# A change to a kernel

A Trainium2 kernel in raw Bass. Each change is traced through the code before it is run; then its result is given, and at the end why.

## The inputs

From the reference program:

~~~python
D_MODEL = 1024
BATCH = 1
SEQ = 512
DEPTH = 2
N_A_LAYERS = DEPTH // 2
N_B_LAYERS = DEPTH - N_A_LAYERS
CONV_WIDTH = 31
N_HEADS = 16
HEAD_DIM = D_MODEL // N_HEADS
D_FF = 4 * D_MODEL
D_PLE = 256
Q_BLOCK = 128
EPS = 1e-6
NEG_BIG = -1e30
DEPTH_2 = 1
LRU_WIDTH = 512
LRU_HEADS = 8
LRU_HEAD_DIM = LRU_WIDTH // LRU_HEADS
LRU_CONV = 4
LRU_C = 8.0
MOBA_HEADS = 8
MOBA_HEAD_DIM = 64
MOBA_WIDTH = MOBA_HEADS * MOBA_HEAD_DIM
MOBA_BLOCK = 256
MOBA_TOPK = 3
MOBA_Q_CHUNK = 16
MEM_LEN = 256
XATTN_HEADS = 4
XATTN_HEAD_DIM = 128
XATTN_WIDTH = XATTN_HEADS * XATTN_HEAD_DIM
N_BRANCH = 3
IN_COLS = 2 * LRU_WIDTH + 3 * MOBA_WIDTH + XATTN_WIDTH + N_BRANCH * D_MODEL
D_FF_2 = 3 * D_MODEL
FFN_CONV = 3
NORM_EPS = 1e-6
_drawn_inputs = setup_inputs
def setup_inputs(seed=0):
    out = dict(first_inputs(seed))
    for name, value in second_inputs(seed + 1).items():
        if name != "x":
            out[name + "_2"] = value
    return out
def setup_inputs(seed=0):
    import zlib
    import numpy as np
    out = dict(_drawn_inputs(seed))
    spreads = {}
    factors = {'mix_norm': 2.74,
     'conv_b_pw1': 5.219,
     'conv_b_dw': 2.767,
     'conv_ln_b': 5.596,
     'kv_norm': 4.45,
     'ple_norm': 8.0,
     'mix_norm_gain_2': 3.655,
     'lru_b_a_2': 29.157,
     'lru_b_x_2': 8.0,
     'mem_norm_gain_2': 8.0,
     'ffn_norm_gain_2': 10.471,
     'ffn_conv_b_2': 29.439,
     'final_norm_gain_2': 22.872,
     'lru_conv_b_2': 3.156}
    for name, (base, spread) in spreads.items():
        noise = np.random.default_rng([zlib.crc32(name.encode()), seed]).standard_normal(out[name].shape)
        drawn = base * np.exp(spread * noise) if base else spread * noise
        out[name] = __import__('jax').numpy.asarray(drawn.astype(out[name].dtype))
    for name, factor in factors.items():
        out[name] = (out[name] * factor).astype(out[name].dtype)
    return out
~~~

## The kernel

This version passes the check below. Parts that the changes do not touch are left out, as marked.

~~~python
from contextlib import ExitStack
import concourse.bass as bass
from concourse import mybir
F32 = mybir.dt.float32
F32R = mybir.dt.float32r
BF16 = mybir.dt.bfloat16
ALU = mybir.AluOpType
ACT = mybir.ActivationFunctionType
AX = mybir.AxisListType
P = 128
S = 512
D = 1024
# ... lines 13 to 72 left out
def build(nc, hbm, out):
# ... lines 74 to 135 left out
    with ExitStack() as ctx:
# ... lines 137 to 492 left out
        def _(pe):
# ... lines 494 to 528 left out
            def slabs_wide(at, x, group):
                bp = Pos(at["blk"] + 4 * group)
                for p in range(2):
# ... lines 532 to 534 left out
                    for t in range(QB):
                        b = bp.slot(4, t) if p else free_bank(bp, t)
                        for k in range(4 * p, 4 * p + 4):
                            X = slice(k % 4 * 256, k % 4 * 256 + 256)
# ... lines 539 to 663 left out
            for k in range(6):
                mean(k)
            slab_xs(Pos(memkv["slab"] + 4), Pos(memkv["blk"] + 4), M, 2)
            mean(6)
            mean(7).then_inc(mean_done, 1)
            def last_values(k0, k1, t=1):
                slab_xs(Pos(memkv["slab"] + 6), Pos(memkv["blk"] + 6), M, t + 1, first=t, k0=k0, k1=k1)
            last_values(0, 8, t=0)
            last_values(0, 2)
            for n, k in enumerate((0, 2, 4)):
                pe.wait_ge(cpair_done, n + 1)
                wide_columns(lsq[k], ms[:, 3], n == 0, False)
                last_values(n + 2, n + 3)
            pe.wait_ge(clast_done, 1)
            wide_columns(lsq[6], ms[:, 3], False, True).then_inc(cvar_done, 1)
            last_values(5, 8)
            spread(1, ln_diag, ms[:, 1])
            keep_busy(10, ms[:, 2], A)
            first_blocks(pw2, B, ln["split"], n=3)
            rest_of(pw2, B, 3, 8)
            def ffn_layer(l, X, H_):
                f = ffn[l]
                src = pw2 if l == 0 else wo
                gemm(f, X, ready=src["split"], hook=lambda: stat(src))
                with pe.Fori(0, 3) as i:
                    for s in range(16):
                        down = s < 8
                        slab_ws(Pos(f["slab"] + 8 + s, 16, i), Pos(f["blk"] + 8 + s, 16, i),
                                H_ if down else X, ready=Pos(f["split"], 8, i) if s == 0 else None)
                for s in range(8):
                    slab_ws(Pos(f["slab"] + 56 + s), Pos(f["blk"] + 56 + s), H_, ready=Pos(f["split"] + 24) if s == 0 else None)
                gemm(gate[l], X, ready=f["split"] + 32, hook=lambda: stat(f))
            ffn_layer(0, A, B)
            def kv_stats():
                stat(gate[0])
                col_stats()
            first_blocks(gq, B, gate[0]["split"], hook=kv_stats)
            rest_of(gq, B, 2, 8)
            pe.wait_ge(lo_done, kvsplit["split"] + 8)
            pe.wait_ge(wf_split, 1)
            for k in range(8):
                for part in (a_hi, a_lo):
                    m = pe.matmul(ms[0:64, 2, :], wf_parts[:, k], part[:, k], start=(k == 0 and part is a_hi), stop=(k == 7), skip_group_check=True)
            m.then_inc(f_stat, 1)
            gemm(gk, A)
            for group in range(2):
                slabs_wide(gv, A, group)
            def head_attention(at, n, queries, keys, values, before):
                t0, N = at["step"], 4 * n
                def S_(i):
                    j, qb = i // 4, ROW_TILE[i % 4]
                    w, bank = (qb + 1) * P, (ms, gp)[i % 2]
                    if i == 1:
                        for c in range(2):
                            wait_evac(pe, before, c)
                    if i >= 2:
                        pe.wait_ge(biased, t0 + 2 * i - 2)
                    for hh in range(2):
                        r = slice(64 * hh, 64 * hh + 64)
                        pe.matmul(bank[:, hh, 0:w], queries[r, j, qb * P:qb * P + P], keys[r, j, 0:w], start=True, stop=False)
                    for hh in range(2):
                        pe.matmul(bank[:, hh, qb * P:w], identb[:], tri[:], start=False, stop=True).then_inc(scored, 1)
                def T_(i):
                    for hh in range(2):
                        s = 2 * i + hh
                        pe.wait_ge(weighted, at["weighted"] + s + 1)
                        if i:
                            pe.wait_ge(pt_copied, at["pt"] + s - 1)
                        for kb in range(ROW_TILE[i % 4] + 1):
                            m = pe.transpose(ms[:, 2 + hh, kb * P:kb * P + P], prob_of[2 * ROW_TILE[i % 4] + hh][:, kb * P:kb * P + P], ident[:])
                        m.then_inc(transposed, 1)
                def V_(i):
                    j, qb = i // 4, ROW_TILE[i % 4]
                    pe.wait_ge(pt_copied, at["pt"] + 2 * i + 2)
                    if i % 4 == 0 and j >= 2:
                        pe.wait_ge(lo_done, at["split"] + j - 1)
                    for kb in range(qb + 1):
                        for hh in range(2):
                            c = j * P + 64 * hh
                            m = pe.matmul(gp[64 * hh:64 * hh + 64, 2 + j % 2, qb * P:qb * P + P], values[:, kb, c:c + 64],
# ... lines 744 to 756 stand in the diff
            def c_stats():
                pe.wait_ge(acc_done, gate[1]["acc"] + 7)
                columns(acc_sq, ms[:, 1])
                pe.wait_ge(fin_acc, 7)
                columns(acc_fin, ms[:, 1, QB:]).then_inc(col_stat, 1)
            first_blocks(gqx, A, fin["split"], n=3, hook=c_stats, hook_k=6)
            spread(2, fin_diag, ms[:, 0])
            rest_of(gqx, A, 3, 4)
            spread(3, var_diag, ms[:, 2])
            def memory_attention():
                at, N = xat, 16
                t0 = at["step"]
                def S_(i):
                    j, t = divmod(i, 4)
                    if t == 0:
                        wait_evac(pe, Pos(gqx["blk"]), j)
                    if i >= 2:
                        pe.wait_ge(exped, t0 + i - 1)
                    pe.matmul(ms[:, i % 2, 0:MEM], qx[:, j, t * P:t * P + P], mk[:, j, :], start=True, stop=True).then_inc(scored, 1)
                def T_(i):
                    pe.wait_ge(weighted, at["weighted"] + i + 1)
                    if i >= 2:
                        pe.wait_ge(pt_copied, at["pt"] + i - 1)
                    for kb in range(2):
                        m = pe.transpose(ms[:, 2 + i % 2, kb * P:kb * P + P], prob[:, i % 4, kb * P:kb * P + P], ident[:])
                    m.then_inc(transposed, 1)
                def V_(i):
                    j, t = divmod(i, 4)
                    if t == 0 and j < 2:
                        wait_evac(pe, Pos(gqx["blk"]), 2 + j)
                    if t == 0 and j >= 2:
                        pe.wait_ge(lo_done, at["split"] + j - 1)
                    pe.wait_ge(pt_copied, at["pt"] + i + 1)
                    for kb in range(2):
                        m = pe.matmul(gp[:, 2 + j % 2, t * P:t * P + P], mv[:, kb, j * P:j * P + P],
                                      probT[i % 4][:, kb * P:kb * P + P], start=(kb == 0), stop=(kb == 1), skip_group_check=True)
                    m.then_inc(pv_done, 1)
                for i in range(N + 4):
                    if i < N:
                        S_(i)
                    if i in (1, N):
                        slab_ws(Pos(gxg["slab"] + i // N), Pos(gxg["blk"] + i // N), A)
                    if 3 <= i < N + 3:
                        T_(i - 3)
                    if i >= 4:
                        V_(i - 4)
            memory_attention()
            def lru_gates(j):
                if j == 0:
                    pe.wait_ge(wg_ready, 64)
                pe.wait_ge(xa_c, 4 * (j + 1))
                if j:
                    pe.wait_ge(l_act, 5 * j - 3)
                    pe.wait_ge(l_moved, 2 * j)
                for hh in range(2):
                    r = slice(64 * hh, 64 * hh + 64)
                    pe.matmul(ms[:, hh, :], wg[r, j], xc[r, j], start=True, stop=True).then_inc(l_gate, 1)
            def branch(n, k0, ysplit, kn, late=4):
                at = br[n]
                for half in range(2):
                    sl, bl = at["slab"] + 6 * half, at["blk"] + 8 * half
                    for s in range(4):
                        if s == late and not half:
                            pe.wait_ge(lo_done, ysplit + kn)
                        slab_ws(Pos(sl + s), Pos(bl + s), A)
                        if n == 2 and s == 1:
                            lru_gates(2 * half)
                    pe.wait_ge(lo_done, ysplit + kn)
                    for s in range(2):
                        slab_ws(Pos(sl + 4 + s), Pos(bl + 4 + 2 * s), B, k0=k0, kk=4)
                        if n == 2 and s == 0:
                            lru_gates(2 * half + 1)
            for c in range(2):
                pe.wait_ge(lo_done, xat["split"] + 3 + c)
                rest_of(gxg, A, 2 + c, 3 + c)
            rest_of(gxg, A, 4, 8)
            branch(2, 4, xat["split"], 4)
            gemm(gqm, A, n_slabs=4)
            gemm(gkm, A, n_slabs=4)
            slabs_wide(gvm, A, 0)
# ... lines 837 to 890 left out
        def _(act):
# ... lines 892 to 1080 left out
            def up_hi(pos, fu, H_, k):
                next_w(pos)
                act.wait_ge(full, fu.at(k + 1))
                act.activation(H_[0][:, k], U[:, k % 2], ACT.Copy).then_inc(hi_done, 1)
            def last_norm_parts(c):
                if c == 0:
                    act.wait_ge(fin_gain_done, 1)
                if c >= 3:
                    act.wait_ge(fin_acc, c - 2)
                dst = acc_fin[:] if c == 0 else U[:, c % 2]
                act.activation(dst, h[:, c], ACT.Square, scale=col("final1", c)).then_inc(fin_sq, 1)
                act.activation(a_hi[:, c], h[:, c], ACT.Copy, scale=fin_gain[:, c:c + 1]).then_inc(hi_done, 1)
            def ffn_layer(l, X, H_):
                f = ffn[l]
                fu = f["full"]
                acc_high(pw2 if l == 0 else wo)
                for k in range(8):
                    if k == 0:
                        finish_norm(pw2 if l == 0 else wo)
                    up_hi(Pos(f["slab"] + k), Pos(fu), H_, k)
                with act.Fori(0, 3) as i:
                    for s in range(8):
                        next_w(Pos(f["slab"] + 8 + s, 16, i))
                    for k in range(8):
                        up_hi(Pos(f["slab"] + 16 + k, 16, i), Pos(fu + 8, 8, i), H_, k)
                for k in range(8):
                    next_of(f, 56 + k)
                    prep(k, X, "ple%d" % l, f, lambda: wait_evac(act, Pos(f["blk"] + 56), k))
                g = gate[l]
                acc_high(f)
                for c in range(9):
                    if c < 8:
                        next_of(g, c)
                        if c == 0:
                            finish_norm(f)
                        wait_evac(act, Pos(g["blk"]), c)
                        act.activation(ms[:, 2 + c % 2], T[:, c % 2], ACT.Sigmoid).then_inc(sg_done, 1)
                    if c >= 1:
                        act.wait_ge(hg_done, g["hg"] + c)
                        if l == 0:
                            prep(c - 1, B, "mix1", g, lambda: None)
                        else:
                            square(c - 1, g)
                            last_norm_parts(c - 1)
            ffn_layer(0, A, B)
            act.wait_ge(blk_done, gate[0]["blk"] + 8)
            acc_high(gate[0])
            for s in range(8):
                next_of(gq, s)
                if s == 0:
                    finish_norm(gate[0])
                    finish_col(0)
                for k in range(2 * s, min(2 * s + 2, 8)):
                    act.activation(a_hi[:, k], h[:, k], ACT.Copy, scale=col("kv", k)).then_inc(hi_done, 1)
                if s == 4:
                    act.wait_ge(wf_ready, 16)
                    act.wait_ge(wf_zero, 1)
                    act.activation(wf_parts[:, :, 0:16], wf[:], ACT.Copy).then_inc(wf_hi_done, 1)
            for s in range(8):
                next_of(gk, s)
                if s == 0:
                    act.wait_ge(f_v, 2)
                    act.activation(T[0:16, 2], T[0:16, 1], ACT.Exp, scale=-1.0).then_inc(f_exp, 1)
            for s in range(4):
                next_of(gv, 2 * s)
                next_of(gv, 2 * s + 1)
            def head_attention(at, X, k0, n):
                t0, N = at["step"], 4 * n
                def E_(s):
                    w = (ROW_TILE[s // 2 % 4] + 1) * P
                    act.wait_ge(biased, t0 + s + 1)
                    p = prob_of[2 * ROW_TILE[s // 2 % 4] + s % 2][:, 0:w]
                    act.activation(p, p, ACT.Exp, scale=-1.0, bias=nmax[:, s % 8:s % 8 + 1], accum_out=rsum[:, s % 8:s % 8 + 1]
                                   ).then_inc(exped, 1)
                def C_(s):
                    w = (ROW_TILE[s // 2 % 4] + 1) * P
                    act.wait_ge(transposed, t0 + s + 1)
                    if s >= 4:
                        act.wait_ge(pv_done, at["pv"] + s // 2 - 1)
                    act.activation(probT[s % 4][:, 0:w], ms[:, 2 + s % 2, 0:w], ACT.Copy).then_inc(pt_copied, 1)
# ... lines 1161 to 1174 stand in the diff
            act.wait_ge(sp_chain, 1)
            act.activation(sp[:, 1], sp[:, 0], ACT.Exp, scale=-1.0).then_inc(sp_e, 1)
            ffn_layer(1, B, A)
            next_of(gqx, 0)
            act.wait_ge(col_var, 2)
            root_of(2, colv2[:], 2.0 ** 20)
            diagonal(2, fin_diag)
            act.activation(rcol[:], colv2[:], ACT.Sqrt).then_inc(col_done, 1)
            root_of(3, colv[:], 2.0 ** 20)
            diagonal(3, var_diag)
            for s in range(1, 4):
                next_of(gqx, s)
            def memory_attention():
                at, N = xat, 16
                t0 = at["step"]
                def E_(i):
                    r = i % 4
                    act.wait_ge(biased, t0 + i + 1)
                    act.activation(prob[:, r, 0:MEM], ms[:, i % 2, 0:MEM], ACT.Exp, bias=nmax[:, r:r + 1],
                                   accum_out=rsum[:, r:r + 1]).then_inc(exped, 1)
                def C_(i):
                    act.wait_ge(transposed, t0 + i + 1)
                    if i >= 4:
                        act.wait_ge(pv_done, at["pv"] + i - 3)
                    act.activation(probT[i % 4][:, 0:MEM], ms[:, 2 + i % 2, 0:MEM], ACT.Copy).then_inc(pt_copied, 1)
                def H_(j):
                    act.wait_ge(pv_done, at["pv"] + 4 * (j + 1))
                    act.activation(b_hi[:, 4 + j], gp[:, 2 + j % 2], ACT.Copy).then_inc(hi_done, 1)
                for i in range(N + 3):
                    if i >= 3:
                        C_(i - 3)
                    if i < N:
                        E_(i)
                    if i >= 8 and i % 4 == 0:
                        H_(i // 4 - 2)
                    if i in (9, 13):
                        next_of(gxg, i // 4 - 2)
                H_(3)
            memory_attention()
            def branch(n):
                at = br[n]
                for half in range(2):
                    bp = Pos(at["blk"] + 8 * half)
                    for s in range(6):
                        next_of(at, 6 * half + s)
                        if s < 4:
                            wait_evac(act, bp, s)
                            act.activation(T[:, s], T[:, s], ACT.Sigmoid).then_inc(sg_done, 1)
            for s in range(2, 8):
                next_of(gxg, s)
            for j in range(4):
                wait_evac(act, Pos(gxg["blk"] + 4), j)
                act.activation(ga[:, j], ga[:, j], ACT.Gelu_apprx_tanh).then_inc(gelu_done, 1)
            def lru_hi(j):
                act.wait_ge(l_y, j + 1)
                act.activation(b_hi[:, j], ms[:, 3], ACT.Copy).then_inc(hi_done, 1)
            def lru_act(j):
                if j:
                    act.wait_ge(l_chain, 7 * j)
                for hh in range(2):
                    r = slice(64 * hh, 64 * hh + 64)
                    act.wait_ge(l_gate, 2 * j + hh + 1)
                    act.activation(km[r, 0], ms[r, hh], ACT.Sigmoid, bias=col("lru_ba", j)[r]).then_inc(l_act, 1)
                act.wait_ge(l_moved, 2 * j + 2)
                act.activation(km[:, 1], km[:, 1], ACT.Sigmoid, bias=col("lru_bx", j)).then_inc(l_act, 1)
                act.wait_ge(l_act, 5 * j + 2)
                if j == 0:
                    act.wait_ge(sp_chain, SP_OPS)
                act.activation(km[:, 3], km[:, 0], ACT.Tanh, scale=sp[:, 7, j:j + 1]).then_inc(l_act, 1)
                act.wait_ge(l_act, 5 * j + 4)
                if j:
                    act.wait_ge(lo_done, lru["split"] + j)
                act.activation(ms[:, 3], km[:, 3], ACT.Sqrt).then_inc(l_act, 1)
            def gate_sigmoid(half, s):
                wait_evac(act, Pos(br[2]["blk"] + 8 * half), s)
                act.activation(T[:, s], T[:, s], ACT.Sigmoid).then_inc(sg_done, 1)
            for half in range(2):
                for s in range(2):
                    next_of(br[2], 6 * half + s)
                    if half and s == 0:
# ... lines 1255 to 1307 left out
            def half_square(n, s):
                X = token_half[n]
# ... lines 1310 to 1331 left out
        def _(v):
# ... lines 1333 to 1492 left out
            def up_block(bp, c, spl, H_, k):
# ... lines 1494 to 1496 left out
                if k >= 1:
                    low_hid(spl, H_, k - 1)
            def low_hid(spl, H_, k):
                v.wait_ge(hi_done, spl.at(k + 1))
                tt(H_[1][:, k], U[:, k % 2], f32(H_[0][:, k]), ALU.subtract).then_inc(lo_done, 1)
# ... lines 1502 to 1505 left out
            def ffn_layer(l, X, H_):
# ... lines 1507 to 1510 left out
                for k in range(8):
                    up_block(Pos(f["blk"]), k, Pos(f["split"]), H_, k)
                low_hid(Pos(f["split"]), H_, 7)
                with v.Fori(0, 3) as i:
                    for k in range(8):
                        add_h(Pos(f["blk"] + 8, 16, i), k)
                    for k in range(8):
                        up_block(Pos(f["blk"] + 16, 16, i), k, Pos(f["split"] + 8, 8, i), H_, k)
                    low_hid(Pos(f["split"] + 8, 8, i), H_, 7)
# ... lines 1520 to 1555 left out
            v.wait_ge(rstd_done, gate[0]["norm"] + 1)
            for k in range(8):
                bp = Pos(gq["blk"])
                wait_blk(v, bp, k)
                b = bp.slot(4, k)
                stt(qT[:, k], gp[:, b], 0.125, rstd[:], ALU.mult, ALU.mult).then_inc(evac[b], 1)
                for n in range(2 * k - 2, min(2 * k, 8)):
                    if n >= 0:
                        low_h(kvsplit, n, A, "kv")
                if k == 5:
                    v.wait_ge(wf_hi_done, 1)
                    tt(wf_parts[:, :, 32:48], wf[:], f32(wf_parts[:, :, 0:16]), ALU.subtract).then_inc(wf_split, 1)
            def v_blocks(at, dst, n):
                for s in range(n):
                    for t in range(QB):
                        bp = Pos(at["blk"] + 4 * s)
                        wait_blk(v, bp, t)
                        b = bp.slot(4, t)
                        v.tensor_scalar(dst[:, t, HALF * s:HALF * s + HALF], gp[:, b], rcol[:, t:t + 1], None,
                                        ALU.mult).then_inc(evac[b], 1)
            R = slice(0, 16)
            f_, ax, e, z, z2, pl = T[R, 0], T[R, 1], T[R, 2], T[R, 3], U[R, 0], U[R, 1]
            chain = [0]
            def link(ins):
                chain[0] += 1
                ins.then_inc(f_chain, 1)
                v.wait_ge(f_chain, chain[0])
            def log1p_z(e, z, z2, rd, lk):
                lk(v.tensor_scalar(z2, e, 2.0, None, ALU.add))
                lk(v.reciprocal(rd, z2))
                lk(tt(z, e, rd, ALU.mult))
                lk(tt(z2, z, z, ALU.mult))
            def log1p_series(z, z2, pl, lk):
                lk(v.tensor_scalar(pl, z2, ATANH[-1], None, ALU.mult))
                for cf in ATANH[-2::-1]:
                    lk(stt(pl, pl, cf, z2, ALU.add, ALU.mult))
                lk(stt(pl, pl, 1.0, z, ALU.add, ALU.mult))
            for k in range(8):
                scaled(kT[:, k], Pos(gk["blk"]), k)
                if k == 0:
                    v.wait_ge(f_stat, 1)
                    link(tt(f_, ms[R, 2], rstd[R], ALU.mult))
                    link(tt(z2, ms[32:48, 2], rstd[32:48], ALU.mult))
                    link(tt(f_, f_, z2, ALU.add))
                    v.tensor_scalar(f_, f_, par[R, COL["b_f"]:COL["b_f"] + 1], None, ALU.add).then_inc(f_v, 1)
                    v.wait_ge(f_v, 1)
                    stt(ax, f_, -1.0, f_, ALU.mult, ALU.max).then_inc(f_v, 1)
                if k == 1:
                    v.wait_ge(f_exp, 1)
                    log1p_z(e, z, z2, ax, link)
                if k == 3:
                    log1p_series(z, z2, pl, link)
                if k == 5:
                    link(v.tensor_scalar(f_, f_, 0.0, None, ALU.min))
                    link(stt(pl, pl, 2.0, f_, ALU.mult, ALU.subtract))
                    link(v.memset(z2, 1.0))
                    v.tensor_tensor_scan(z, z2, pl, 0.0, ALU.mult, ALU.add).then_inc(f_v, 1)
            v.wait_ge(col_done, 1)
            v_blocks(gv, v_s, 2)
            def head_attention(at, X, k0, n, bias_of, ready):
                t0, N = at["step"], 4 * n
                def B_(s):
                    j, qb, hh = s // 8, ROW_TILE[s // 2 % 4], s % 2
                    w = (qb + 1) * P
                    if s % 8 < 2:
                        ready(2 * j + hh)
                    v.wait_ge(scored, t0 + s + 1)
                    if s >= 8:
                        v.wait_ge(transposed, t0 + s - 7)
                    v.sem_inc(step_open, 1)
                    v.tensor_tensor_reduce(prob_of[2 * qb + hh][:, 0:w], (ms, gp)[s // 2 % 2][:, hh, 0:w], bias_of(2 * j + hh, qb, w), -1.0, 3e38,
                                           ALU.add, ALU.min, nmax[:, s % 8:s % 8 + 1]).then_inc(biased, 1)
                def R_(i):
                    r, qb = 2 * i % 8, ROW_TILE[i % 4]
                    v.wait_ge(exped, t0 + 2 * i + 2)
                    v.reciprocal(rinv[:, r:r + 2], rsum[:, r:r + 2]).then_inc(sum_inv, 2)
                    v.wait_ge(sum_inv, t0 + 2 * i + 2)
                    for hh in range(2):
                        p = prob_of[2 * qb + hh][:, 0:(qb + 1) * P]
                        v.tensor_scalar(p, p, rinv[:, r + hh:r + hh + 1], None, ALU.mult).then_inc(weighted, 1)
                def L_(j):
                    v.wait_ge(hi_done, at["split"] + j + 1)
                    tt(X[1][:, k0 + j], gp[:, 2 + j % 2], f32(X[0][:, k0 + j]), ALU.subtract).then_inc(lo_done, 1)
                for i in range(N + 1):
# ... lines 1640 to 1649 stand in the diff
            for k in range(9):
                if k < 8:
                    add_h(Pos(wo["blk"]), k)
                if k >= 1:
                    prep(wo, k - 1, B, "ffn1")
            chain_sp = [0]
            def link_sp(ins):
                chain_sp[0] += 1
                ins.then_inc(sp_chain, 1)
                v.wait_ge(sp_chain, chain_sp[0])
            lam = par[:, COL["lam"]:COL["lam"] + 4]
            link_sp(stt(sp[:, 0], lam, -1.0, lam, ALU.mult, ALU.max))
            v.wait_ge(sp_e, 1)
            log1p_z(sp[:, 1], sp[:, 2], sp[:, 3], sp[:, 5], link_sp)
            log1p_series(sp[:, 2], sp[:, 3], sp[:, 4], link_sp)
            link_sp(v.tensor_scalar(sp[:, 6], lam, -1.0, 0.0, ALU.mult, ALU.max))
            link_sp(stt(sp[:, 6], sp[:, 4], 2.0, sp[:, 6], ALU.mult, ALU.add))
            link_sp(v.tensor_scalar(sp[:, 7], sp[:, 6], 4.0, None, ALU.mult))
            assert chain_sp[0] == SP_OPS
            ffn_layer(1, B, A)
            def link_fin(ins, n):
                ins.then_inc(fin_chain, 1)
                v.wait_ge(fin_chain, n)
            v.wait_ge(col_stat, 2)
            link_fin(v.tensor_scalar(colv[:], ms[:, 1, 0:QB], EPS, None, ALU.add), 1)
            link_fin(v.reciprocal(colv[:], colv[:]), 2)
            link_fin(tt(colv2[:], ms[:, 1, QB:2 * QB], colv[:], ALU.mult), 3)
            link_fin(v.tensor_scalar(colv2[:], colv2[:], EPS, None, ALU.add), 4)
            link_fin(v.reciprocal(colv2[:], colv2[:]), 5)
            tt(colv2[:], colv2[:], colv[:], ALU.mult).then_inc(col_var, 1)
            diagonal(2, fin_diag)
            diagonal(3, var_diag)
            v.wait_ge(row_done, 3)
            v.tensor_copy(rstd[:], ms[:, 0]).then_inc(fin_rows, 1)
            v.wait_ge(fin_rows, 1)
            for k in range(4):
                bp = Pos(gqx["blk"])
                wait_blk(v, bp, k)
                stt(qx[:, k], gp[:, bp.slot(4, k)], float(P) ** -0.5, rstd[:], ALU.mult, ALU.mult).then_inc(evac[bp.slot(4, k)], 1)
            v.wait_ge(row_done, 4)
            v.tensor_copy(var[:], ms[:, 2]).then_inc(fin_rows, 1)
            def memory_attention():
                at, N = xat, 16
                t0 = at["step"]
                def M_(i):
                    v.wait_ge(scored, t0 + i + 1)
                    v.tensor_reduce(nmax[:, i % 4:i % 4 + 1], ms[:, i % 2, 0:MEM], AX.X, ALU.max, negate=True).then_inc(biased, 1)
                def R_(i):
                    r = i % 4
                    v.wait_ge(exped, t0 + i + 1)
                    v.reciprocal(rinv[:, r:r + 1], rsum[:, r:r + 1]).then_inc(sum_inv, 1)
                    v.wait_ge(sum_inv, t0 + i + 1)
                    p = prob[:, r, 0:MEM]
                    v.tensor_scalar(p, p, rinv[:, r:r + 1], None, ALU.mult).then_inc(weighted, 1)
                def L_(j):
                    v.wait_ge(hi_done, at["split"] + j + 1)
                    tt(b_lo[:, 4 + j], gp[:, 2 + j % 2], f32(b_hi[:, 4 + j]), ALU.subtract).then_inc(lo_done, 1)
# ... lines 1707 to 1716 stand in the diff
                at = br[n]
                for half in range(2):
                    bp = Pos(at["blk"] + 8 * half)
                    if n != 2 and half:
                        v.wait_ge(gm_done, at["gm"] + 4)
                    for c in range(4):
                        scaled(T[:, c], bp, c)
                    for c in range(4):
                        v.wait_ge(sg_done, at["sg"] + 4 * half + c + 1)
                        wait_blk(v, bp, 4 + c)
                        b, m = bp.slot(4, 4 + c), merged[:, 4 * half + c]
                        if n == 2:
                            tt(m, gp[:, b], T[:, c], ALU.mult).then_inc(evac[b], 1)
                        else:
                            tt(T[:, c], gp[:, b], T[:, c], ALU.mult).then_inc(evac[b], 1)
                            wait_evac(v, bp, 4 + c)
                            tt(m, m, T[:, c], ALU.add).then_inc(gm_done, 1)
                        if n == 1 and half:
                            low(mrg["split"], c, a_lo[:, c], merged[:, c], a_hi[:, c])
            v.wait_ge(pad_zero, 2)
            for j in range(4):
                scaled(xap[:, j, 3:], Pos(gxg["blk"]), j)
            for j in range(4):
                scaled(ga[:, j], Pos(gxg["blk"] + 4), j)
                for t in range(4):
                    src = xap[:, j, t:t + S]
                    if t == 0:
                        wait_evac(v, Pos(gxg["blk"]), j)
                        m = v.tensor_scalar(xc[:, j], src, col("lru_w", j), col("lru_b", j), ALU.mult, ALU.add)
                    else:
                        v.wait_ge(xa_c, 4 * j + t)
                        m = stt(xc[:, j], src, col("lru_w", 4 * t + j), xc[:, j], ALU.mult, ALU.add)
                    m.then_inc(xa_c, 1)
            lch = [0]
            def link_l(ins):
                lch[0] += 1
                ins.then_inc(l_chain, 1)
                v.wait_ge(l_chain, lch[0])
            def lru_move(j):
                for hh in range(2):
                    v.wait_ge(l_gate, 2 * j + hh + 1)
                    v.tensor_copy(km[64 * hh:64 * hh + 64, 1], ms[64 - 64 * hh:128 - 64 * hh, hh]).then_inc(l_moved, 1)
            def lru_root(j):
                v.wait_ge(l_act, 5 * j + 4)
                if j:
                    v.wait_ge(lo_done, lru["split"] + j)
                link_l(v.tensor_scalar(U[:, 0], km[:, 3], 1.0, None, ALU.add))
                link_l(v.reciprocal(U[:, 0], U[:, 0]))
                link_l(v.tensor_scalar(km[:, 2], U[:, 0], 2.0, -1.0, ALU.mult, ALU.add))
            def lru_input(j):
                v.wait_ge(l_act, 5 * j + 5)
                link_l(tt(ms[:, 3], ms[:, 3], U[:, 0], ALU.mult))
                link_l(stt(ms[:, 3], ms[:, 3], 2.0, km[:, 1], ALU.mult, ALU.mult))
                link_l(tt(ms[:, 3], ms[:, 3], xc[:, j], ALU.mult))
            def lru_scan(j):
                link_l(v.tensor_tensor_scan(ms[:, 2], km[:, 2], ms[:, 3], 0.0, ALU.mult, ALU.add))
                v.wait_ge(gelu_done, j + 1)
                tt(ms[:, 3], ms[:, 2], ga[:, j], ALU.mult).then_inc(l_y, 1)
            def lru_low(j):
                low(lru["split"], j, b_lo[:, j], ms[:, 3], b_hi[:, j])
            def gate_in(half, c):
                scaled(T[:, c], Pos(br[2]["blk"] + 8 * half), c)
            def gate_out(half, c):
                bp = Pos(br[2]["blk"] + 8 * half)
                v.wait_ge(sg_done, br[2]["sg"] + 4 * half + c + 1)
                wait_blk(v, bp, 4 + c)
                b = bp.slot(4, 4 + c)
                tt(merged[:, 4 * half + c], gp[:, b], T[:, c], ALU.mult).then_inc(evac[b], 1)
            for half in range(2):
                gate_in(half, 0)
                gate_in(half, 1)
                lru_move(2 * half)
                lru_root(2 * half)
                gate_in(half, 2)
                lru_input(2 * half)
                gate_in(half, 3)
                lru_scan(2 * half)
                gate_out(half, 0)
                lru_low(2 * half)
                gate_out(half, 1)
# ... lines 1797 to 1866 left out
            def half_sum(n):
                X = token_half[n]
# ... lines 1869 to 1879 left out
            def half_out(n, bank, a, b):
                X = token_half[n]
# ... lines 1882 to 1987 left out
~~~

## The check

Each version is built for the chip and then run in the instruction-level simulator with its race detector on. The run must end, and the outputs must be finite and agree with the reference within bounds. A version can fail by a data race, a semaphore race, a deadlock, NaN or inf, wrong values, a read of memory that it has not written, or a refusal by the build. The simulator fills memory that was never written with NaN and refuses most reads of bytes that still belong to an earlier tile. The race detector takes semaphore waits and drains, with what follows from them, as order. Queue order serves between TensorE's matmuls and transposes, except in the row-tile case below; on another engine it does not order a compute instruction's write after an earlier compute instruction's read, whatever the distance. It also counts as data races, when nothing orders them, two engines on one PSUM bank and 32-partition quadrant, reads included; two matmuls from different row tiles of one tiling mode into one bank and quadrant; and two Pool instructions in which different Q7 cores both read or both write the same 16 partitions, the cores being counted from each operand's start partition. A wait on an engine's compute instruction covers its earlier compute instructions. Most reads of SBUF or PSUM bytes last written under another tensor's name are refused, padding included.

## Change 1, to the kernel above

~~~diff
--- before.py
+++ after.py
@@ -744,13 +744,17 @@
                                           probT[(2 * i + hh) % 4][:, kb * P:kb * P + P], start=(kb == 0), stop=(kb == qb),
                                           skip_group_check=True)
                     m.then_inc(pv_done, 1)
-                for i in range(N + 4):
+                for i in range(0, N + 4, 2):
                     if i < N:
                         S_(i)
-                    if 3 <= i < N + 3:
-                        T_(i - 3)
+                        S_(i + 1)
+                    if 2 <= i < N + 2:
+                        T_(i - 2)
                     if i >= 4:
                         V_(i - 4)
+                        V_(i - 3)
+                    if 2 <= i < N + 2:
+                        T_(i - 1)
             head_attention(fox, 8, qT, kT, v_s, Pos(gv["blk"] + 4))
             gemm(wo, A, ready=fox["split"])
             ffn_layer(1, B, A)
@@ -1161,14 +1165,14 @@
                 def H_(j):
                     act.wait_ge(pv_done, at["pv"] + 4 * (j + 1))
                     act.activation(X[0][:, k0 + j], gp[:, 2 + j % 2], ACT.Copy).then_inc(hi_done, 1)
-                for i in range(N + 3):
+                for i in range(N + 2):
                     for s in (2 * i, 2 * i + 1):
-                        if i >= 3:
-                            C_(s - 6)
+                        if i >= 2:
+                            C_(s - 4)
                         if i < N:
                             E_(s)
-                    if i >= 8 and i % 4 == 0:
-                        H_(i // 4 - 2)
+                    if i >= 7 and i % 4 == 3 and i < N + 1:
+                        H_((i - 7) // 4)
                 H_(n - 1)
             head_attention(fox, A, 0, 8)
             add_and_prep(wo, B, "ffn1")
@@ -1640,10 +1644,10 @@
                     if i < N:
                         B_(2 * i)
                         B_(2 * i + 1)
+                    if i >= 9 and i % 4 == 1:
+                        L_((i - 9) // 4)
                     if i:
                         R_(i - 1)
-                    if i >= 8 and i % 4 == 0:
-                        L_(i // 4 - 2)
                 L_(n - 1)
             head_attention(fox, A, 0, 8, lambda r, qb, w: fbias[:, r % 4, 0:w],
                            lambda r: v.wait_ge(bias_ready[r % 4], 16 * (r // 4 + 1)))
@@ -1707,10 +1711,10 @@
                 for i in range(N + 1):
                     if i < N:
                         M_(i)
+                    if i >= 9 and i % 4 == 1:
+                        L_((i - 9) // 4)
                     if i:
                         R_(i - 1)
-                    if i >= 8 and i % 4 == 0:
-                        L_(i // 4 - 2)
                 L_(3)
             memory_attention()
             def branch(n, last=False):
~~~

### Trace

1. The diff, hunk by hunk.
 - PE `head_attention` (N = 32, n = 8): the loop now steps by two and issues S_(i), S_(i+1), T_(i-2), V_(i-4), V_(i-3), T_(i-1). It touches ms[:,0:4], gp[:,0:4], probT, and semaphores scored, transposed, pv_done.
 - ACT `head_attention`: C_ lags by two steps instead of three, `range(N + 2)`, and H_ moves to i = 7, 11, ... It touches probT, X[0], hi_done.
 - DVE `head_attention`: L_ moves ahead of R_ and to trips with i % 4 == 1 from i = 9. It touches X[1], gp[:,2:4], lo_done.
 - DVE `memory_attention` (N = 16): the same L_ move. It touches b_lo[:,4:8], lo_done.

2. PE coverage. Trip 0: S0, S1. Trip 2: S2, S3, T0, T1. Trip 4: S4, S5, T2, V0, V1, T3. Trip 32: no S, then T30, V28, V29, T31. Trip 34: V30, V31. `range(0, 36, 2)` ends at 34, so each of S, T and V runs 0 to 31 once, in order.

3. ACT coverage. C_(s-4) for i from 2 to 33 covers s = 0 to 63. H_ needs i % 4 == 3 and 7 <= i < 33: i = 7, 11, 15, 19, 23, 27, 31 give H_0 to H_6, and the trailing `H_(n - 1)` gives H_7. That is eight increments of hi_done.

4. Does the tighter order deadlock at the start? S3 waits biased >= t0+4, which B_(2), B_(3) supply in DVE trip 1 after scored reaches 4 from S0 and S1.
 T0 waits weighted 1 and 2 from R_(0) in DVE trip 1; its exped 2 comes from ACT trip 0. T1 waits weighted 3 and 4 from R_(1) in DVE trip 2, behind B_(4), B_(5), which need S2, already issued. T1 also waits pt_copied 1 and 2, from C_0 and C_1 in ACT trip 2, which need T0's transposed 1 and 2.
 In trip 4, V1 waits pt_copied 4: C_3 in ACT trip 3 needs T1. T3 waits pt_copied 5 and 6: C_4 and C_5 need T2, issued earlier in that trip. The start moves.

5. Are buffers still protected with the shorter lag? T_ writes ms[:,2+hh] at step s after `pt_copied >= at["pt"] + s - 1`, so C_(s-2), the previous reader of that bank, is done. C_(s) rewrites probT[s%4] after `pv_done >= at["pv"] + s // 2 - 1`, so V_ of step s//2 - 2 has finished. S_(i) rewrites its bank pair after biased 2i-2, meaning both B_ of step i-2 have finished. prob_of is rewritten by B_(s) after transposed s-7, meaning T of s-8. These ranges close without leaning on queue distance.
 Row tiles: S_ uses partitions 0-63 for bank 0 and 64-127 for bank 1, so the two half-array row tiles write different banks.

6. Middle trip for gp[:,2+j%2]. V_8 (j = 2, PE trip 12) waits `lo_done >= at["split"] + 1`. L_0 runs in DVE trip 9 after B_(18), B_(19); B_(18) needs S9 (PE trip 8) and transposed 11 (T5, PE trip 6). L_0 waits hi_done split+1 from H_0 in ACT trip 7, which needs pv_done 4, V_3 in PE trip 6. T10, ahead of V_8, waits R_(10) in DVE trip 11, later than L_0. No cycle there.

7. DVE coverage of L_. The printed loop line above the hunk is `for i in range(N + 1):`, unchanged, so i runs 0 to 32. The old condition, i = 8, 12, ..., 32, gave L_0 to L_6. The new one, `i >= 9 and i % 4 == 1`, gives i = 9, 13, 17, 21, 25, 29, that is L_0 to L_5. L_6 would need i = 33, which the loop never reaches. Then `L_(n - 1)` is L_7. Only seven L_ run: L_6 is skipped.

8. What does the missing L_6 cost inside the attention? V_28 (j = 7) waits lo_done >= split+6, which L_0 to L_5 supply. L_7 waits hi_done split+8, supplied by H_7. So head attention ends on every engine, with lo_done at split+7 instead of split+8, and A's low half for k = 6 still holding its earlier contents.

9. Who waits for the eighth? PE goes to `gemm(wo, A, ready=fox["split"])`, whose body is left out. The split has eight parts (n = 8, k0 = 0), and printed consumers wait on such counts, e.g. `pe.wait_ge(lo_done, kvsplit["split"] + 8)`. For the eighth low part the gemm needs split+8.
 Can another increment fill it? The next printed DVE work after L_7 is `add_h(Pos(wo["blk"]), k)` and only then `prep(wo, ...)`; add_h consumes blocks of that same gemm. PE waits for DVE's lo_done and DVE waits for PE's block. A weaker gemm wait would still leave all later absolute thresholds one short.

10. `memory_attention` on DVE: `range(N + 1)` is 0 to 16. The new condition gives i = 9 and 13, L_0 and L_1; L_2 would need i = 17. With the trailing L_3, three of four run, while `branch` waits `lo_done, ysplit + kn` = xat split + 4. Here the PE and ACT loops are unchanged, so V_12 (j = 3) waits split+2, which is still met. The shortage recurs, but after the first.

11. Is a wrong value or race met before the stall? The stale k = 6 low part was written earlier under the same name, so it is initialised; a product using it would be slightly wrong, but the outputs depend on a gemm that does not finish. The changed PSUM and probT accesses are ordered by steps 4 to 6. The lost increment is certain on every schedule. The forecast is a hang: PE at the output projection's last low part, with DVE waiting for its blocks.

Verdict before the run: it deadlocks (chance of passing: 3 in 100).

### Result

The version deadlocked.

~~~text
DeadlockException: Deadlock detected!
simulate(): machine quiescent with 22 timeline(s) still parked — deadlock:
  core 0 I-10588: parked on SemWait { wait: SyncWait { sync_type: semaphore, id: 106, ant_name: Some("evacuated0"), wait_mode: sem_ge_imm, wait_value: Some(37), wait_reg: None }, receive_overhead_ns: 8 }
  core 0 I-13472: parked on SemWait { wait: SyncWait { sync_type: semaphore, id: 104, ant_name: Some("blk_done"), wait_mode: sem_ge_imm, wait_value: Some(145), wait_reg: None }, receive_overhead_ns: 7 }
  core 0 I-244: parked on SemWait { wait: SyncWait { sync_type: semaphore, id: 111, ant_name: Some("lo_done"), wait_mode: sem_ge_imm, wait_value: Some(88), wait_reg: None }, receive_overhead_ns: 0 }
[cut]
~~~

## Trying a fix

Steps 7 to 9 found it. The `lo_done` wait for 88 is likely the output projection's wait for the eighth part; `blk_done` 145 and `evacuated0` 37 then both name its unfinished first block. The message is cut. Step 10's memory slip needs the same mend.

~~~diff
--- before.py
+++ after.py
@@ -1649,4 +1649,5 @@
                     if i:
                         R_(i - 1)
+                L_(n - 2)
                 L_(n - 1)
             head_attention(fox, A, 0, 8, lambda r, qb, w: fbias[:, r % 4, 0:w],
@@ -1716,4 +1717,5 @@
                     if i:
                         R_(i - 1)
+                L_(2)
                 L_(3)
             memory_attention()
~~~

Each attention now issues every `L_` once and in order: L_0 to L_5, then L_6 and L_7 for n = 8; L_0 and L_1, then L_2 and L_3 in the memory. The last `V_` group needs only the loop's parts, so the late pair closes no cycle, and both follow the final `R_` as before the change. The remaining risk is a race in the new PE order that the hang hid, or in left-out callers. Chance of passing: 88 in 100.

The patched version passed the check.

The run confirms the hang is gone; the patched version was not run on a chip. The patch cures the fault by issuing the skipped call in each attention, and adds no wait beyond the `hi_done` wait inside that call, which the kernel before the change had too. L_6 and L_2 again follow the last `R_`. That the waits were the output projection's rested on a left-out body. The memory hunk was not run alone, so its need rests on the count.

## Why change 1 failed

The deciding rule comes from the code: `wait_ge` needs every counted increment, so a stage moved to a later trip must still run once for each part. Before the change `if i >= 8 and i % 4 == 0:` reached i = N, the last trip of `range(N + 1)`, and the trailing call gave the last part. A chip would hang too, since the missing increment is absent from the program itself (not run).

The trace in hindsight. The forecast was right, by the real cause. Step 7 decided it, and step 9 followed the shortfall to the gemm and `add_h`. Step 9 rested on the left-out gemm body for the exact wait; the parked waits on `lo_done` and `blk_done` fit its picture, though the message does not name the lines. Step 10's second shortage, L_2 in `memory_attention`, is real by count but lies after the stall and was not reached in the failing run; the patched version has it repaired. The pass also supports what steps 2 to 6 say of the reordered PE and ACT loops, in the simulator, since those loops stand unchanged there.

To carry over. When a software-pipelined stage is moved to a later trip, recount every index it emits up to the loop's last trip, the trailing call included, and compare the total with the semaphore counts that consumers wait for.
